# A change to a kernel

A Trainium2 kernel in Tile. Each change is traced through the code before it is run; then its result is given, and at the end why.

## The inputs

From the reference program:

~~~python
D_MODEL = 1024
BATCH = 1
SEQ = 256
DEPTH = 2
RET_HEADS = 4
RET_DK = 256
RET_DV = 512
RET_CHUNK = 128
MLA_HEADS = 8
MLA_NOPE = 128
MLA_ROPE = 64
MLA_V = 128
MLA_Q_RANK = 256
MLA_KV_RANK = 256
ATTN_Q_BLOCK = 128
MOBA_HEADS = 16
MOBA_DH = D_MODEL // MOBA_HEADS
MOBA_BLOCK = 256
MOBA_TOPK = 3
MOBA_Q_CHUNK = 32
ROPE_THETA = 10000.0
LN_EPS = 1e-5
RMS_EPS = 1e-6
NEG = -1e30
DN_ALPHA = (2.0 * DEPTH) ** 0.25
DN_BETA = (8.0 * DEPTH) ** -0.25
N_EVEN = (DEPTH + 1) // 2
N_ODD = DEPTH // 2
RET_W = RET_HEADS * RET_DV
MLA_W = MLA_HEADS * MLA_V
MOBA_W = MOBA_HEADS * MOBA_DH
EVEN_SPLITS = (RET_HEADS * RET_DK, RET_HEADS * RET_DK, RET_W, RET_W,
               MLA_Q_RANK, MLA_KV_RANK, MLA_ROPE, MLA_W)
EVEN_IN = sum(EVEN_SPLITS)
ODD_SPLITS = (MOBA_W, MOBA_W, MOBA_W, MOBA_W)
ODD_IN = sum(ODD_SPLITS)
kernel_name = "hybrid_retention_mla_moba_deepnorm"
_drawn_inputs = setup_inputs
def setup_inputs(seed: int = 0) -> dict:
    key = jax.random.key(seed)
    ks = jax.random.split(key, 16)
    f32 = jnp.float32
    nrm = lambda k, shape, fan_in, gain=1.0: jax.random.normal(k, shape, f32) * (gain * fan_in ** -0.5)
    x = jax.random.normal(ks[0], (BATCH, SEQ, D_MODEL), f32)
    offs = jax.random.randint(ks[1], (BATCH, 1), 0, 1024, dtype=jnp.int32)
    positions = (offs + jnp.arange(SEQ, dtype=jnp.int32)[None, :]).astype(jnp.int32)
    return {
        "x": x,
        "positions": positions,
        "w_in_even": nrm(ks[2], (N_EVEN, D_MODEL, EVEN_IN), D_MODEL),
        "q_norm_even": 1.0 + 0.02 * jax.random.normal(ks[3], (N_EVEN, MLA_Q_RANK), f32),
        "w_uq_even": nrm(ks[4], (N_EVEN, MLA_Q_RANK, MLA_HEADS * (MLA_NOPE + MLA_ROPE)), MLA_Q_RANK),
        "kv_norm_even": 1.0 + 0.02 * jax.random.normal(ks[5], (N_EVEN, MLA_KV_RANK), f32),
        "w_ukv_even": nrm(ks[6], (N_EVEN, MLA_KV_RANK, MLA_HEADS * (MLA_NOPE + MLA_V)), MLA_KV_RANK),
        "w_out_even": nrm(ks[7], (N_EVEN, RET_W + MLA_W, D_MODEL), RET_W + MLA_W, DN_BETA),
        "w_in_odd": nrm(ks[8], (N_ODD, D_MODEL, ODD_IN), D_MODEL),
        "w_out_odd": nrm(ks[9], (N_ODD, MOBA_W, D_MODEL), MOBA_W, DN_BETA),
        "ln_g": 1.0 + 0.02 * jax.random.normal(ks[10], (DEPTH, D_MODEL), f32),
        "ln_b": 0.02 * jax.random.normal(ks[11], (DEPTH, D_MODEL), f32),
    }
def setup_inputs(seed=0):
    import zlib
    import numpy as np
    out = dict(_drawn_inputs(seed))
    spreads = {}
    factors = {'q_norm_even': 8.0, 'w_uq_even': 2.955, 'kv_norm_even': 8.0}
    for name, (base, spread) in spreads.items():
        noise = np.random.default_rng([zlib.crc32(name.encode()), seed]).standard_normal(out[name].shape)
        drawn = base * np.exp(spread * noise) if base else spread * noise
        out[name] = __import__('jax').numpy.asarray(drawn.astype(out[name].dtype))
    for name, factor in factors.items():
        out[name] = (out[name] * factor).astype(out[name].dtype)
    return out
~~~

## The kernel

This version passes the check below. Parts that the changes do not touch are left out, as marked.

~~~python
import math
from contextlib import ExitStack
import numpy as np
import concourse.bass as bass
import concourse.tile as tile
from concourse import mybir
from concourse._compat import with_exitstack
F32 = mybir.dt.float32
F32R = mybir.dt.float32r
BF16 = mybir.dt.bfloat16
I32 = mybir.dt.int32
AF = mybir.ActivationFunctionType
OP = mybir.AluOpType
AX = mybir.AxisListType
P = 128
S = 256
NT = S // P
DM = 1024
KD = DM // P
RH, RDK, RDV = 4, 256, 512
MH, MN, MR, MV = 8, 128, 64, 128
CH, CD = 16, 64
LN_EPS = 1e-5
RMS_EPS = 1e-6
ALPHA = 4.0 ** 0.25
# ... lines 26 to 32 stand in the diff
CPT = 3, 3, 4, 5
MRG = 1, 2, 2, 6
CSC = 3, 3, 3, 3
CAV = 4, 4, 4, 1
MSC = 2, 2, 2, 2
MPT = 5, 4, 3, 3
MAV = 3, 1, 3, 3
# ... lines 40 to 100 stand in the diff
    parts, n = [], 0
    def add(name, a):
        nonlocal n
        CST[name] = (n, n + a.shape[1])
        n += a.shape[1]
        parts.append(np.asarray(a, np.float32))
    i = np.arange(P)
    add("ident", np.eye(P))
    add("mask", np.concatenate([np.zeros((P, P)), np.where(i[None, :] <= i[:, None], 0.0, -1e30)], 1))
    inv_r = np.float32(1.0) / np.power(np.float32(THETA), np.linspace(0.0, 1.0, RDK // 2, dtype=np.float32))
    add("inv_r", inv_r.astype(np.float32)[:, None])
    d = np.arange(0, MR, 2, dtype=np.float32) / np.float32(MR)
    inv = np.float32(1.0) / np.power(np.float32(THETA), d)
    add("inv", np.broadcast_to(inv.astype(np.float32)[None, :], (P, MR // 2)))
    q = np.arange(S)
    for h in range(RH):
        rel = (q[None, :] - i[:, None]).astype(np.float64)
        lg = math.log(1.0 - 2.0 ** (-5.0 - h))
        DEC.append(np.where(rel >= 0, np.exp(lg * np.maximum(rel, 0.0)), 0.0) * RDK ** -0.5)
    for name, width in (("gq", 2), ("gkv", 2), ("posn", NT), ("pos", S)):
        CST[name] = (n, n + width)
        n += width
    return np.ascontiguousarray(np.concatenate(parts, 1)), n
# ... lines 124 to 130 stand in the diff
    even = ctx.enter_context(ExitStack())
# ... lines 132 to 138 stand in the diff
        nc.tensor.matmul(o, ca(a[0]), cb(b[0]), start=start, stop=False, skip_group_check=True)
        nc.tensor.matmul(o, ca(a[1]), cb(b[0]), start=False, stop=False, skip_group_check=True)
        state["mm"] = nc.tensor.matmul(o, ca(a[0]), cb(b[1]), start=False, stop=stop, skip_group_check=True)
    def split_to(hi, lo, src):
        done = nc.scalar.activation(hi, src, AF.Copy)
        nc.vector.tensor_tensor(lo, src, hi.bitcast(F32), op=OP.subtract)
        return done
    def split(src, shape, name, pool=None, tag=None, bufs=1):
        pool = pool or wk
        tag = tag or name
        hi = pool.tile(shape, F32R, name=name + "_h", tag=tag + "_h", bufs=bufs)
# ... lines 150 to 164 stand in the diff
        return ks, [t.rearrange("p (k c) -> p k c", c=len(cols)) for t in wsplit(raw, n, tags)]
    def wsplit(raw, n, tags):
        if not tags:
            return split(raw, [P, n], "w", wp, "w", WBUFS)
        hi, lo = [wk.tile([P, n], F32R, name="w_" + t, tag=t) for t in tags]
# ... lines 170 to 178 stand in the diff
                continue
            try:
                with tc.issue_after(state["mm"].ins):
                    wait = next(entry[1])
            except StopIteration:
                todo.remove(entry)
                continue
            entry[0] = state["tick"] + (wait or 1)
            if wait:
                return
    def until(ready):
        while not ready():
            tick()
# ... lines 192 to 197 left out
    idle = wk.tile([P, 512], BF16, name="idle", tag="sd")
    nc.vector.memset(idle, 0.0)
    pidle = at("pidle")
    for _ in range(WARM):
        nc.tensor.matmul(pidle, idle[:, :P], idle, start=True, stop=True)
    xT_hi = cp.tile([P, KD, S], F32R, name="xT_hi")
    xT_lo = cp.tile([P, KD, S], F32R, name="xT_lo")
# ... lines 205 to 211 stand in the diff
    ident = cc("ident")
    mask = cc("mask")
    gqn, gkvn = cc("gq"), cc("gkv")
    posn_i, pos_i = cc("posn").bitcast(I32), cc("pos").bitcast(I32)
    pm = [[(pp, at)[j](f"pm{t}{j}") for j in range(2)] for t in range(NT)]
    xn = [cp.tile([P, DM], F32, name=f"xn{t}") for t in range(NT)]
    homes = [None] * 4 + [n + e for n in ("rqk", "mqk", "rv") for e in ("_h", "_l")]
    first = [fetch("m", 0 if i == 1 else S, homes[i]) for i in range(KD + 1)]
    for i, (raw, n, ks, cols) in enumerate(first):
# ... lines 221 to 230 stand in the diff
            for t in range(NT):
                mm3(pm[t][j][:, :288], x_rows(k), wv, lambda z: z[:, t * P:(t + 1) * P],
                    lambda z: z[:, i2 * 288:(i2 + 1) * 288], start=k == 0, stop=k == KD - 1)
    H2 = MR // 2
# ... lines 235 to 240 left out
    ang = wk.tile([P, 2 * S], F32, name="ang", tag="rot_a")[:, :na]
# ... lines 242 to 265 left out
        nc.scalar.activation(cos, za, AF.Sin, bias=halfpi, scale=-1.0)
    def rope(src, t, nt, nh, dst, tag=None):
# ... lines 268 to 271 left out
        nc.vector.tensor_tensor(v(dst, H2), v(src, H2), c4, op=OP.mult)
        s4 = sinn[:, t:t + nt, :, :].rearrange("p t a d -> p t (a d)")[:, :, None, :].to_broadcast([P, nt, nh, MR])
        nc.vector.tensor_tensor(v(b, MR), v(src, MR), s4, op=OP.mult)
        bv, dv = [z.rearrange("p (n a d) -> p n a d", a=2, d=H2) for z in (b, dst)]
        nc.vector.tensor_tensor(dv, dv, bv[:, :, ::-1, :], op=OP.add)
    def transposed(srcs, n, hi, lo):
        for d in range(0, n, 2):
            pt = at("pt")
            pv = pt.rearrange("p (k s) -> p k s", k=2)
            for t in range(NT):
                for k in range(2):
                    nc.tensor.transpose(pv[:, k, t * P:(t + 1) * P], srcs[t][:, (d + k) * P:(d + k + 1) * P], ident)
            split_to(hi[:, d:d + 2, :], lo[:, d:d + 2, :], pv)
    lat = []
    got_qpe = []
    def latents():
        for j, g in ((0, gqn), (1, gkvn)):
            r = wk.tile([P, NT], F32, name=f"rms{j}")
            for t in range(NT):
                junk = wk.tile([P, 256], F32, name="junk", tag="og")
                nc.scalar.activation(junk, pm[t][j][:, :256], AF.Square, accum_out=r[:, t:t + 1])
            nc.vector.tensor_scalar(r, r, 1.0 / 256, RMS_EPS, op0=OP.mult, op1=OP.add)
            rs = wk.tile([P, NT], F32, name=f"rrms{j}")
            nc.gpsimd.tensor_tensor(rs, r, mhalf, op=OP.pow)
            nt = wk.tile([P, NT, 256], F32, name="latn", tag="rT_h", bufs=2)
            latn = [nt[:, t, :] for t in range(NT)]
            for t in range(NT):
                nc.scalar.activation(latn[t], pm[t][j][:, :256], AF.Copy, scale=rs[:, t:t + 1])
            lat.append((latn, g))
# ... lines 301 to 308 left out
        for j in range(2):
# ... lines 310 to 315 left out
            hi, lo = [z[:, 2 * j:2 * j + 2, :] for z in both]
            for k in range(2):
                nc.scalar.activation(hi[:, k, :], pv[:, k, :], AF.Copy, scale=g[:, k:k + 1])
                nc.vector.scalar_tensor_tensor(lo[:, k, :], pv[:, k, :], g[:, k:k + 1],
                                               hi[:, k, :].bitcast(F32), op0=OP.mult, op1=OP.subtract)
            lat[j] = (hi, lo)
        kds = []
        for t in range(NT):
            kd = wk.tile([P, 2, MR], F32, name="kd", tag="kd", bufs=2)
            rope(mks[t], t, 1, 1, kd[:, 0, :])
            nc.vector.tensor_copy(kd[:, 1, :], kd[:, 0, :])
            kds.append(kd)
        yield LAT2
        pk = at("pk")
        for t in range(NT):
            nc.tensor.transpose(pk[:, t * P:(t + 1) * P], kds[t].rearrange("p a d -> p (a d)"), ident)
        lat.append(split(pk[:, :S], [P, S], "kpe"))
        yield 1
    def block_proj(name, lhs, tiles, nk=KD):
        done = 0
        while done < nk:
            ks, wv = load(name)
            for i, k in enumerate(ks):
                for t in range(NT):
                    mm3(tiles[t], lhs(k), wv, lambda z: z[:, t * P:(t + 1) * P], lambda z: z[:, i, :],
                        start=done == 0, stop=done == nk - 1)
                done += 1
            tick()
    def blockT_proj(name, o):
        ov = o.rearrange("p (c s) -> p c s", c=2)
        for _ in range(2):
            ks, wv = load(name)
            for i, k in enumerate(ks):
                for c in range(2):
                    mm3(ov[:, c, :], wv, x_rows(k), lambda z: z[:, i, c * P:(c + 1) * P], lambda z: z,
                        start=k == 0 and c == 0, stop=k == KD - 1)
            tick()
    def gate(src, shape, name, bufs):
        s = wk.tile(shape, F32, name=name, tag=name, bufs=bufs)
        nc.scalar.activation(s, src, AF.Tanh, scale=0.5)
        nc.vector.scalar_tensor_tensor(s, s, 1.0, src, op0=OP.add, op1=OP.mult)
        return s
    def rstd_of(stats, eps, half):
        mv = wk.tile([P, 2], F32, name="mv", tag="mv", bufs=4)
        nc.vector.bn_aggr(mv, stats)
        r = wk.tile([P, 2], F32, name="rstd", tag="rstd", bufs=4)
        sc = 4.0 if half else 1.0
        nc.vector.tensor_scalar(r[:, 1:2], mv[:, 1:2], eps, sc, op0=OP.add, op1=OP.mult)
        nc.gpsimd.tensor_tensor(r[:, 0:1], r[:, 1:2], mhalf[:, :1], op=OP.pow)
# ... lines 365 to 371 stand in the diff
            ks, wv = load("qk")
            for i, k in enumerate(ks):
                for c in range(4):
                    mm3(v4[c // 2][:, c % 2, :], wv, x_rows(k), lambda z: z[:, i, c * P:(c + 1) * P],
                        lambda z: z, start=k == 0 and c % 2 == 0, stop=k == KD - 1)
            tick()
        qkT = []
        both = [wk.tile([P, 4, S], F32R, name="rqk_" + e, tag="rqk_" + e) for e in "hl"]
        for n, p in enumerate(v4):
            a = wk.tile([P, 2, S], F32, name="rot_a", tag="rot_a")
            b = wk.tile([P, 2, S], F32, name="rot_b", tag="rot_b")
            nc.vector.tensor_tensor(a, p, cosr[:, None, :].to_broadcast([P, 2, S]), op=OP.mult)
            nc.vector.tensor_tensor(b, p, sinr, op=OP.mult)
            nc.vector.tensor_tensor(a, a, b[:, ::-1, :], op=OP.add)
# ... lines 386 to 392 stand in the diff
                mm3(pst[:, :S], kT, qT, lambda z: z[:, c, :P], lambda z: z[:, c, :], start=c == 0, stop=c == 1)
# ... lines 394 to 435 stand in the diff
        vl = wk.tile([P, NT, RDV], F32R, name="rv_l", tag="rv_l")
# ... lines 437 to 447 stand in the diff
        nm = wk.tile([P, 2, nh], F32, name=tag + "_m", tag=tag + "_m", bufs=3)
        sm = wk.tile([P, 2, nh], F32, name=tag + "_s", tag=tag + "_s", bufs=3)
# ... lines 450 to 456 stand in the diff
                nc.scalar.activation(prob[:, j, a:b], neg[:, :b - a], AF.Exp, bias=nm[:, i, j:j + 1], scale=-1.0,
                                     accum_out=sm[:, i, j:j + 1])
        rinv = wk.tile([P, 2, nh], F32, name=tag + "_i", tag=tag + "_i", bufs=3)
        nc.vector.tensor_scalar(sm, sm, 2.0, None, op0=OP.mult)
        nc.vector.reciprocal(rinv, sm)
        for j in range(nh):
            for i, (a, b) in enumerate(parts):
                nc.scalar.activation(prob[:, j, a:b], prob[:, j, a:b], AF.Copy, scale=rinv[:, i, j:j + 1])
        return prob
    def causal_scores(o, q, k):
        for t, a, n in ((0, 0, P), (1, P, S)):
            mm3(o[:, a:a + n], q, k, lambda y: y[:, t * P:(t + 1) * P], lambda y: y[:, :n], start=t == 0)
# ... lines 469 to 483 left out
    def rotary_queries():
        _, wv = load("uqr")
        pr = [pp("pr") for t in range(NT)]
        for t in range(NT):
            for k in range(2):
                mm3(pr[t], lat[0], wv, lambda z: z[:, k, t * P:(t + 1) * P], lambda z: z[:, k, :],
                    start=k == 0, stop=k == 1)
        qr = []
        for t in range(NT):
            z = wk.tile([P, MH * MR], F32, name="qr", tag="ro", bufs=2)
            rope(pr[t], t, 1, MH, z, "rot_b")
            qr.append(z)
        hi, lo = [wk.tile([P, MH // 2, S], F32R, name="qpe_" + e) for e in "hl"]
        lat.append((hi, lo))
        def later():
            while 3 not in catT:
                yield 0
            transposed(qr, MH // 2, hi, lo)
            got_qpe.append(1)
            yield 1
        add(later(), QR)
        tick()
    def mla(p):
        qlat, kvlat, kpe, qpe = lat
        pg = pp("pmg")
        blockT_proj("mg", pg)
        sg = gate(pg, [P, 512], "mgate", 1)
        both = [wk.tile([P, 4, S], F32R, name="mqk_" + e, tag="mqk_" + e) for e in "hl"]
        def nope(wv, l, n):
            pn = pp("pn")
            pv = pn.rearrange("p (a s) -> p a s", a=2)
            for k in range(2):
                for a in range(2):
                    mm3(pv[:, a, :], wv, l, lambda z: z[:, k, a * P:(a + 1) * P], lambda z: z[:, k, :],
                        start=k == 0 and a == 0, stop=k == 1)
            hi, lo = [z[:, 2 * n:2 * n + 2, :] for z in both]
            split_to(hi, lo, pv)
            return hi, lo
        _, uq = load("uq")
        qn = nope(uq, qlat, 0)
        tick()
        _, ukv = load("ukv")
# ... lines 526 to 533 left out
        def attend():
# ... lines 535 to 539 left out
            paired_scores(sc, [z[:, p, :] for z in qpe], kpe, False)
            prob = softmax(sc, (MN + MR) ** -0.5, "msm", 1)
            yield MPT[p]
            pTs = [prob_T(prob, a, "pT", 2) for a in range(2)]
            yield MAV[p]
            po = at("pom")
            pov = po.rearrange("p (a s) -> p a s", a=2)
            for a in range(2):
                av(pov[:, a, :], pTs[a], v, slice(a * P, (a + 1) * P), start=a == 0)
            og = wk.tile([P, 2, S], F32, name="mog", tag="og")
            nc.vector.tensor_tensor(og, pov, sg.rearrange("p (a s) -> p a s", a=2), op=OP.mult)
            hi, lo = split(og, [P, 2, S], f"mT{p}", tag="mT", bufs=2)
            for i in range(2):
                catT[16 + 2 * p + i] = (hi[:, i, :], lo[:, i, :])
            yield 1
        add(attend(), MSC[p])
    def out_proj(name, ks, src, last, between, pieces, spare=(), nxt=""):
        acc = [[(a, b, (pp if a % 512 == 0 else at)("acc")) for a, b in pieces[t]] for t in range(NT)]
        def part(n, wv, t, cols=None):
            for a, b, o in [cols] if cols else acc[t]:
                mm3(o[:, :b - a], src[ks[n]], wv, lambda z: z[:, t * P:(t + 1) * P],
                    lambda z: z[:, 0, a:b], start=n == 0, stop=n == len(ks) - 1)
        n0 = len(ks) - last
        early = [load(name)[1] for _ in range(3)]
        for t in range(NT):
            for n in range(3):
                until(lambda: ks[n] in src)
                part(n, early[n], t)
                tick()
        for n in range(3, n0):
            _, wv = load(name)
# ... lines 571 to 574 left out
        held = [load(name, spare[i] if i < len(spare) else None)[1] for i in range(last)]
        ahead = [(n, load(n)) for n in nxt]
        for cols in acc[0]:
# ... lines 578 to 583 left out
        for cols in acc[1]:
# ... lines 585 to 589 left out
    def layer_norm(y, acc, alpha, g, b, square, after):
# ... lines 591 to 610 left out
        else:
            st = wk.tile([P, n, 6], F32, name="lst", tag="lst", bufs=2)
# ... lines 613 to 618 left out
        for sl in parts[:2]:
            nc.vector.scalar_tensor_tensor(y[:, sl], y[:, sl], mv[:, 0:1], g[:, sl], op0=OP.subtract, op1=OP.mult)
        for j, sl in enumerate(parts):
            if j > 1:
                nc.vector.scalar_tensor_tensor(y[:, sl], y[:, sl], mv[:, 0:1], g[:, sl], op0=OP.subtract, op1=OP.mult)
            state["normed"] = nc.vector.scalar_tensor_tensor(y[:, sl], y[:, sl], r[:, 0:1], b[:, sl],
                                                             op0=OP.mult, op1=OP.add)
            if after:
                after(j, sl)
    def affine_rows(layer, tags):
        pair = []
        for src, tag in zip((lng, lnb), tags):
            tl = wk.tile([P, DM], F32, name=f"{tag}_ln{layer}", tag=tag)
            nc.scalar.dma_start(tl, bass.AP(tensor=src.tensor, offset=src.offset + layer * DM, ap=[[0, P], [1, DM]]))
# ... lines 633 to 656 stand in the diff
            pt = at("pt")
            pv = pt.rearrange("p (k s) -> p k s", k=4)
            for i in range(4):
                nc.tensor.transpose(pv[:, i, :], xn[t][:, (d + i) * P:(d + i + 1) * P], ident)
            sl = (slice(None), slice(d, d + 4), slice(t * P, (t + 1) * P))
            state["turned"] = split_to(xT_hi[sl], xT_lo[sl], pv)
# ... lines 663 to 669 stand in the diff
    oT = {}
    cost = wk.tile([P, S], F32, name="cost")
    sint = wk.tile([P, 2, S], F32, name="sint")
    four = wk.tile([P, 2, NT, 4, H2], F32, name="four")
    for e, z in enumerate((cosn, sinn[:, :, 0, :])):
        nc.vector.tensor_copy(four[:, e], z[:, :, None, :].to_broadcast([P, NT, 4, H2]))
    def tables():
        pt = at("pt")
# ... lines 678 to 693 left out
    def attend_odd(q, qT, kT, v, got):
        st = {}
        def first():
# ... lines 697 to 703 left out
        def third():
            for d in range(2):
                po = at("poc")
# ... lines 707 to 726 left out
    def value_chunk(i, wv, ks, t):
        for j, k in enumerate(ks):
            mm3(vs[i][t], x_rows(k), wv, lambda z: z[:, t * P:(t + 1) * P], lambda z: z[:, j, :],
                start=k == 0, stop=k == KD - 1)
    for t in range(NT):
        for n, (_, (ks, wv)) in enumerate(held):
            if turns and n == len(held) - 1:
                turns.pop(0)()
                turns.pop(0)()
            value_chunk(n // 4, wv, ks, t)
    tables()
    values = []
# ... lines 739 to 747 stand in the diff
    for i in range(2):
        hi, lo = [wk.tile([P, NT, 512], F32R, name=f"cv{i}_{e}") for e in "hl"]
        for t in range(NT):
            split_to(hi[:, t, :], lo[:, t, :], vs[i][t])
# ... lines 752 to 758 stand in the diff
        nc.vector.tensor_tensor(a, pv, cost[:, None, :].to_broadcast([P, 2, S]), op=OP.mult)
        nc.vector.tensor_tensor(b, pv, sint, op=OP.mult)
        nc.vector.tensor_tensor(a, a, b[:, ::-1, :], op=OP.add)
        return split(a, [P, 2, S], f"c{n}", bufs=2)
    for q in range(4):
        got = {}
# ... lines 765 to 771 stand in the diff
            (nc.sync, nc.scalar, nc.sync)[j].dma_start(out[t * P:(t + 1) * P, cols], xn[t][:, cols])
        if t == 0:
            state.pop("normed")
# ... lines 775 to 787 stand in the diff
def kernel(x, positions, w_in_even, q_norm_even, w_uq_even, kv_norm_even, w_ukv_even,
           w_out_even, w_in_odd, w_out_odd, ln_g, ln_b):
    import concourse.bacc as bacc
    from concourse.bass_utils import run_bass_kernel_spmd
    A = np.asarray
    mats = {"in0": A(w_in_even)[0], "uq": A(w_uq_even)[0], "ukv": A(w_ukv_even)[0], "out0": A(w_out_even)[0],
            "in1": A(w_in_odd)[0], "out1": A(w_out_odd)[0]}
    xs = A(x)[0]
    pos = np.ascontiguousarray(A(positions)[0], np.int32).view(np.float32)
    arrays = {
# ... lines 798 to 815 stand in the diff
~~~

## The check

Each version is built for the chip and then run in the instruction-level simulator with its race detector on. The run must end, and the outputs must be finite and agree with the reference within bounds. A version can fail by a data race, a semaphore race, a deadlock, NaN or inf, wrong values, a read of memory that it has not written, or a refusal by the build. The simulator fills memory that was never written with NaN and refuses most reads of bytes that still belong to an earlier tile. Tile gives a tile its slot at its first write; tiles of one tag take their slots in the order in which the code first writes them, while other ready work may be reordered; a deadlock over slots is found when the kernel is built. The race detector takes semaphore waits and drains, with what follows from them, as order. Queue order serves between TensorE's matmuls and transposes, except in the row-tile case below; on another engine it does not order a compute instruction's write after an earlier compute instruction's read, whatever the distance. It also counts as data races, when nothing orders them, two engines on one PSUM bank and 32-partition quadrant, reads included; two matmuls from different row tiles of one tiling mode into one bank and quadrant; and two Pool instructions in which different Q7 cores both read or both write the same 16 partitions, the cores being counted from each operand's start partition. A wait on an engine's compute instruction covers its earlier compute instructions. Most reads of SBUF or PSUM bytes last written under another tensor's name are refused, padding included.

## Change 1, to the kernel above

~~~diff
--- before.py
+++ after.py
@@ -26,7 +26,8 @@
 THETA = 10000.0
 MAGIC = 12582912.0
 PI_HI = 3.1415925
-WBUFS = 6
+WBUFS = 5
+RAWN = 3
 TAIL = 5
 HOLD = 5
 SCO = 6, 4, 5, 8
@@ -40,61 +41,62 @@
 VAL = 1, 2, 1, 1
 LAT1, LAT2, QR = 5, 1, 7
 WARM = 9
+RATE = 11
+RAWS = tuple(f"r{i}" for i in range(RAWN + 4))
+WRAWS = RAWS[RAWN:]
 OFF = np.cumsum([0, 1024, 1024, 2048, 2048, 256, 256, 64, 1024])
 O_RQ, O_RK, O_RV, O_RG, O_MQ, O_MKV, O_MKR, O_MG = [int(v) for v in OFF[:8]]
 def _r(a, n):
     return list(range(a, a + n))
 def _plan():
-    units = []
+    units = {}
+    def chunk(name, mat, ks, cols):
+        units.setdefault(name, []).append((mat, ks, cols))
     def block(name, mat, cols, ks=_r(0, KD)):
         n = DM // len(cols)
         for i in range(0, len(ks), n):
-            units.append((name, mat, ks[i:i + n], cols))
+            chunk(name, mat, ks[i:i + n], cols)
     mcols = _r(O_MQ, 256) + _r(O_MKR, 32), _r(O_MKV, 256) + _r(O_MKR + 32, 32)
     for k in range(KD):
         for cols in mcols if k == 0 else (mcols[0] + mcols[1],):
-            units.append(("m", "in0", [k], cols))
-    assert len(units) == KD + 1
+            chunk("m", "in0", [k], cols)
     order = []
     for r in range(RH):
         order += _r(4 * r, 4) + _r(16 + 2 * r, 2) if r < RH - 1 else _r(16 + 2 * r, 2) + _r(4 * r, 4)
-    def even_head(h, mid=None):
+    for h in range(RH):
         ev = [h * RDK + 2 * i for i in range(RDK // 2)]
         od = [c + 1 for c in ev]
         block("qk", "in0", [O_RQ + c for c in ev + od] + [O_RK + c for c in ev + od])
-        if mid:
-            mid(h)
-        block("v", "in0", _r(O_RV + h * RDV, RDV))
-        block("g", "in0", _r(O_RG + h * RDV, RDV))
-    def even_pair(h):
+        if h == 0:
+            block("v", "in0", _r(O_RV + h * RDV, RDV))
+            block("g", "in0", _r(O_RG + h * RDV, RDV))
+        else:
+            for j in range(2):
+                for ks in (_r(0, 4), _r(4, 4)):
+                    for o in (O_RV, O_RG):
+                        chunk("w", "in0", ks, _r(o + h * RDV + 256 * j, 256))
         block("mg", "in0", _r(O_MG + 256 * h, 256))
         w = MN + MR
         a, b = 2 * h * w, (2 * h + 1) * w
-        units.append(("uq", "uq", [0, 1], _r(a, MN) + _r(b, MN)))
+        chunk("uq", "uq", [0, 1], _r(a, MN) + _r(b, MN))
         w = MN + MV
         a, b = 2 * h * w, (2 * h + 1) * w
-        units.append(("ukv", "ukv", [0, 1], _r(a, MN) + _r(b, MN) + _r(a + MN, MV) + _r(b + MN, MV)))
-    even_head(0)
-    units.append(("uqr", "uq", [0, 1], sum((_r(h * (MN + MR) + MN, MR) for h in range(MH)), [])))
-    for h in range(RH):
-        if h:
-            even_head(h, even_pair if h == RH - 1 else None)
-        if h == 2:
-            for j in range(2):
-                block("oa", "out0", _r(512 * j, 512), order[:12])
-        if h < RH - 1:
-            even_pair(h)
+        chunk("ukv", "ukv", [0, 1], _r(a, MN) + _r(b, MN) + _r(a + MN, MV) + _r(b + MN, MV))
+    chunk("uqr", "uq", [0, 1], sum((_r(h * (MN + MR) + MN, MR) for h in range(MH)), []))
+    for j in range(2):
+        block("oa", "out0", _r(512 * j, 512), order[:12])
     block("ob", "out0", _r(0, DM), order[12:])
     for i in range(2):
-        block("v", "in1", _r(2 * DM + 512 * i, 512))
+        block("cv", "in1", _r(2 * DM + 512 * i, 512))
     for i in range(4):
         for j, n in enumerate("qk"):
             c = j * DM + 256 * i
-            block(n, "in1", sum((_r(c + CD * a + 32 * e, 32) for e in range(2) for a in range(4)), []))
-        block("g", "in1", _r(3 * DM + 256 * i, 256))
+            block("c" + n, "in1", sum((_r(c + CD * a + 32 * e, 32) for e in range(2) for a in range(4)), []))
+        block("cg", "in1", _r(3 * DM + 256 * i, 256))
     block("o1", "out1", _r(0, DM))
     return units, order
-PLAN, OUT_ORDER = _plan()
+CHUNKS, OUT_ORDER = _plan()
+WORDS = P * (KD * S + sum(len(ks) * len(cols) for u in CHUNKS.values() for _, ks, cols in u))
 CST = {}
 DEC = []
 def _consts():
@@ -124,7 +126,7 @@
 CONSTS, NCST = _consts()
 DECAY = np.ascontiguousarray(np.stack(DEC, 1), np.float32)
 @with_exitstack
-def trunk(ctx, tc, x, lng, lnb, w, cst, dec, out):
+def trunk(ctx, tc, stream, x, xt, lng, lnb, w, cst, dec, out):
     nc = tc.nc
     cp = ctx.enter_context(tc.tile_pool(name="const", bufs=1))
     wp = ctx.enter_context(tc.tile_pool(name="weights", bufs=1))
@@ -132,7 +134,9 @@
     wk = even.enter_context(tc.tile_pool(name="even", bufs=1))
     ps = ctx.enter_context(tc.tile_pool(name="psum", bufs=1, space=bass.MemoryType.PSUM))
     def pp(name):
-        return ps.tile([P, 512], F32, name=name, tag="pp", bufs=4)
+        tags = state["pp"]
+        state["ppn"] += 1
+        return ps.tile([P, 512], F32, name=name, tag=tags[state["ppn"] % len(tags)])
     def at(name):
         return ps.tile([P, 512], F32, name=name, tag="at", bufs=4)
     def mm3(o, a, b, ca, cb, start=False, stop=False):
@@ -150,15 +154,22 @@
         lo = pool.tile(shape, F32R, name=name + "_l", tag=tag + "_l", bufs=bufs)
         split_to(hi, lo, src)
         return hi, lo
-    state = {"u": 0, "off": 0, "tick": 0}
-    def fetch(name, extra=0, home=None):
-        tag, _, ks, cols = PLAN[state["u"]]
-        assert tag == name, (tag, name)
+    state = {"off": 0, "tick": 0, "pp": ("p0", "p1", "p2", "p3"), "ppn": -1, "raw": RAWS, "rawn": -1}
+    left = {n: list(u) for n, u in CHUNKS.items()}
+    at_off = {}
+    def fetch(name, extra=0, home=None, unit=None):
+        mat, ks, cols = unit or left[name].pop(0)
         n = len(ks) * len(cols) + extra
-        raw = wk.tile([P, n], F32, name="raw", tag=home) if home else wp.tile([P, n], F32, name="raw", tag="raw", bufs=4)
-        nc.sync.dma_start(raw, bass.AP(tensor=w.tensor, offset=w.offset + state["off"], ap=[[n, P], [1, n]]))
-        state["u"] += 1
-        state["off"] += n * P
+        if not home:
+            state["rawn"] += 1
+            home = state["raw"][state["rawn"] % len(state["raw"])]
+        raw = wk.tile([P, n], F32, name="raw", tag=home)
+        key = mat, tuple(ks), tuple(cols)
+        if key not in at_off:
+            at_off[key] = state["off"]
+            stream.append((mat, ks, cols, extra))
+            state["off"] += n * P
+        nc.sync.dma_start(raw, bass.AP(tensor=w.tensor, offset=w.offset + at_off[key], ap=[[n, P], [1, n]]))
         return raw, n, ks, cols
     def load(name, tags=None, raw=None):
         raw, n, ks, cols = raw or fetch(name)
@@ -170,9 +181,20 @@
         split_to(hi, lo, raw)
         return hi, lo
     todo = []
+    wino_steps = []
     def add(task, wait=1):
         todo.append([state["tick"] + wait, task])
     def tick():
+        slot()
+        state["due"] = state.get("due", 0) + RATE
+        while state["due"] >= 10:
+            state["due"] -= 10
+            if wino_steps:
+                if next(wino_steps[0], None) is None:
+                    wino_steps.pop(0)
+                else:
+                    slot()
+    def slot():
         state["tick"] += 1
         for entry in list(todo):
             if entry[0] > state["tick"]:
@@ -205,7 +227,6 @@
     def x_rows(k):
         return xT_hi[:, k, :], xT_lo[:, k, :]
     cs = cp.tile([P, NCST], F32, name="cs")
-    decay = wk.tile([P, RH, S], F32, name="decay", tag="decay")
     def cc(name):
         a, b = CST[name]
         return cs[:, a:b]
@@ -221,10 +242,9 @@
         k = ks[0]
         if i != 1:
             at_act = split_to(xT_hi[:, k, :], xT_lo[:, k, :], raw[:, :S])
-            for at_k, dst, src in ((2, cs, cst), (4, decay, dec)):
-                if k == at_k:
-                    with tc.issue_after(at_act.ins):
-                        nc.scalar.dma_start(dst, src)
+            if k == 2:
+                with tc.issue_after(at_act.ins):
+                    nc.scalar.dma_start(cs, cst)
         wv = wsplit(raw[:, n - len(cols):], len(cols), None)
         for i2 in range(len(cols) // 288):
             j = max(i2, int(i == 1))
@@ -365,7 +385,9 @@
         nc.vector.scalar_tensor_tensor(r[:, 1:2], mv[:, 0:1], -1.0, r[:, 0:1], op0=OP.mult, op1=OP.mult)
         return r
     catT = {}
-    def retention(h, mid=None):
+    def retention(h, got):
+        decay = wk.tile([P, S], F32, name="decay", tag="decay")
+        nc.scalar.dma_start(decay, dec[:, h, :])
         pq, pkk = pp("pq"), pp("pkk")
         v4 = [z.rearrange("p (c s) -> p c s", c=2) for z in (pq, pkk)]
         for _ in range(KD // 2):
@@ -386,7 +408,6 @@
             qkT.append([z[:, 2 * n:2 * n + 2, :] for z in both])
             split_to(*qkT[n], a)
         qT, kT = qkT
-        got = {}
         def scores():
             pst = at("pst")
             for c in range(2):
@@ -394,42 +415,41 @@
             for c in range(2):
                 mm3(pst[:, S:S + P], kT, qT, lambda z: z[:, c, P:], lambda z: z[:, c, P:], stop=c == 1)
             sd = wk.tile([P, S + P], F32, name="sd", tag="sd")
-            nc.vector.tensor_tensor(sd[:, :S], pst[:, :S], decay[:, h, :], op=OP.mult)
-            nc.vector.tensor_tensor(sd[:, S:], pst[:, S:S + P], decay[:, h, :P], op=OP.mult)
+            nc.vector.tensor_tensor(sd[:, :S], pst[:, :S], decay, op=OP.mult)
+            nc.vector.tensor_tensor(sd[:, S:], pst[:, S:S + P], decay[:, :P], op=OP.mult)
             got["sT"] = split(sd, [P, S + P], "sT")
             yield 1
-        def values():
-            while "v" not in got or "sT" not in got:
-                yield 0
-            sT, v = got["sT"], got["v"]
-            po = [at("po") for t in range(NT)]
-            mm3(po[0], sT, v[0], lambda z: z[:, :P], lambda z: z, start=True, stop=True)
-            mm3(po[1], sT, v[0], lambda z: z[:, P:S], lambda z: z, start=True)
-            mm3(po[1], sT, v[1], lambda z: z[:, S:], lambda z: z, stop=True)
-            got["o"] = []
-            for t in range(NT):
-                st = wk.tile([P, 6], F32, name="st", tag="st", bufs=2)
-                nc.vector.bn_stats(st, po[t])
-                r = rstd_of(st, LN_EPS, True)
-                o = wk.tile([P, RDV], F32, name="ro", tag="ro", bufs=2)
-                state["late"] = nc.scalar.activation(o, po[t], AF.Identity, scale=r[:, 0:1], bias=r[:, 1:2])
-                got["o"].append(o)
-            yield 1
-        def merge():
-            while "o" not in got:
-                yield 0
-            for t in range(NT):
-                nc.vector.tensor_tensor(got["o"][t], got["o"][t], got["g"][t], op=OP.mult)
-            yield MRG[h]
-            hi = wk.tile([P, 4, S], F32R, name=f"rT{h}_h", tag="rT_h", bufs=2)
-            lo = wk.tile([P, 4, S], F32R, name=f"rT{h}_l", tag="rT_l", bufs=2)
-            transposed(got["o"], 4, hi, lo)
-            for i in range(4):
-                catT[4 * h + i] = (hi[:, i, :], lo[:, i, :])
-            yield 1
         add(scores(), SCO[h])
-        if mid:
-            mid(h)
+    def values(h, got):
+        while "v" not in got or "sT" not in got:
+            yield 0
+        sT, v = got["sT"], got["v"]
+        po = [at("po") for t in range(NT)]
+        mm3(po[0], sT, v[0], lambda z: z[:, :P], lambda z: z, start=True, stop=True)
+        mm3(po[1], sT, v[0], lambda z: z[:, P:S], lambda z: z, start=True)
+        mm3(po[1], sT, v[1], lambda z: z[:, S:], lambda z: z, stop=True)
+        got["o"] = []
+        for t in range(NT):
+            st = wk.tile([P, 6], F32, name="st", tag="st", bufs=2)
+            nc.vector.bn_stats(st, po[t])
+            r = rstd_of(st, LN_EPS, True)
+            o = wk.tile([P, RDV], F32, name="ro", tag="ro", bufs=2)
+            nc.scalar.activation(o, po[t], AF.Identity, scale=r[:, 0:1], bias=r[:, 1:2])
+            got["o"].append(o)
+        yield 1
+    def merge(h, got):
+        while "o" not in got:
+            yield 0
+        for t in range(NT):
+            nc.vector.tensor_tensor(got["o"][t], got["o"][t], got["g"][t], op=OP.mult)
+        yield MRG[h]
+        hi = wk.tile([P, 4, S], F32R, name=f"rT{h}_h", tag="rT_h", bufs=2)
+        lo = wk.tile([P, 4, S], F32R, name=f"rT{h}_l", tag="rT_l", bufs=2)
+        transposed(got["o"], 4, hi, lo)
+        for i in range(4):
+            catT[4 * h + i] = (hi[:, i, :], lo[:, i, :])
+        yield 1
+    def values_gate(h, got):
         pvv = [pp("pv") for t in range(NT)]
         block_proj("v", x_rows, pvv)
         vh = wk.tile([P, NT, RDV], F32R, name="rv_h", tag="rv_h")
@@ -437,11 +457,100 @@
         for t in range(NT):
             split_to(vh[:, t, :], vl[:, t, :], pvv[t])
         got["v"] = [(vh[:, t, :], vl[:, t, :]) for t in range(NT)]
-        add(values(), VAL[h])
+        add(values(h, got), VAL[h])
         pg = [pp("pg") for t in range(NT)]
         block_proj("g", x_rows, pg)
         got["g"] = [gate(pg[t], [P, RDV], "rgate", 2) for t in range(NT)]
-        add(merge())
+        add(merge(h, got))
+    def x_sums():
+        halves = []
+        for j in range(2):
+            r = wk.tile([P, 4, S], F32, name="xraw", tag="mqk_" + "hl"[j])
+            nc.sync.dma_start(r, xt[:, 4 * j:4 * j + 4, :])
+            halves.append(r)
+        a = [[halves[j][:, :, t * P:(t + 1) * P] for j in range(2)] for t in range(NT)]
+        tmp = [wk.tile([P, 2, 4, P], F32, name="xsum", tag="rT_l", bufs=2) for _ in range(2)]
+        s1, s3, mz, ms4 = [tmp[i // 2][:, i % 2] for i in range(4)]
+        nc.vector.tensor_tensor(s1, a[1][0], a[1][1], op=OP.subtract)
+        nc.vector.tensor_tensor(s3, a[0][0], a[1][0], op=OP.subtract)
+        nc.vector.tensor_tensor(mz, s1, a[0][0], op=OP.subtract)
+        nc.vector.tensor_tensor(ms4, mz, a[0][1], op=OP.add)
+        out = []
+        for i, z in enumerate(tmp):
+            hi, lo = [wk.tile([P, 2, 4, P], F32R, name=f"xs{i}_{e}", tag=f"xs{i}_{e}") for e in "hl"]
+            split_to(hi, lo, z)
+            out += [(hi[:, n], lo[:, n]) for n in range(2)]
+        return out
+    def wino(h, got):
+        s1, s3, mz, ms4 = sums
+        xa = [[[z[:, 4 * j:4 * j + 4, t * P:(t + 1) * P] for z in (xT_hi, xT_lo)] for j in range(2)] for t in range(NT)]
+        vh = wk.tile([P, NT, RDV], F32R, name="rv_h", tag="rv_h")
+        vl = wk.tile([P, NT, RDV], F32R, name="rv_l", tag="rv_l")
+        g = [wk.tile([P, RDV], F32, name="rgate", tag="rgate", bufs=2) for t in range(NT)]
+        def product(o, xs, b, first, last):
+            hi, lo = [z.rearrange("p (k c) -> p k c", c=256) for z in wsplit(b, DM, None)]
+            for k in range(4):
+                mm3(o, xs, (hi, lo), lambda z: z[:, k, :], lambda z: z[:, k, :],
+                    start=first and k == 0, stop=last and k == 3)
+        def plus(dst, src):
+            nc.vector.tensor_tensor(dst, dst, src, op=OP.add)
+        for j in range(2):
+            sl = slice(256 * j, 256 * j + 256)
+            units = left["w"][:4]
+            del left["w"][:4]
+            raws = [None] * 5
+            def get(i):
+                state["wrn"] = state.get("wrn", -1) + 1
+                raws[i] = fetch("w", home=WRAWS[state["wrn"] % len(WRAWS)], unit=units[min(i, 3)])[0]
+            pa = ps.tile([P, 512], F32, name="pwa", tag="p2")
+            pe = ps.tile([P, 512], F32, name="pwe", tag="p3")
+            oa, of, oe = pa[:, :256], pa[:, 256:], pe[:, :256]
+            get(0)
+            product(oa, xa[0][0], raws[0], True, False)
+            yield 1
+            get(2)
+            product(of, xa[0][1], raws[2], False, True)
+            get(1)
+            get(3)
+            plus(raws[0], raws[1])
+            vt = wk.tile([P, 256], F32, name="vt", tag="vt")
+            c11 = wk.tile([P, 256], F32, name="c11", tag="c11")
+            nc.scalar.activation(c11, of, AF.Copy)
+            nc.vector.tensor_tensor(vt, oa, c11, op=OP.add)
+            split_to(vh[:, 0, sl], vl[:, 0, sl], vt)
+            plus(raws[1], raws[3])
+            plus(raws[3], raws[0])
+            yield 1
+            product(oa, mz, raws[3], False, False)
+            u2 = wk.tile([P, 256], F32, name="u2", tag="u2")
+            nc.scalar.activation(u2, oa, AF.Copy)
+            plus(raws[2], raws[3])
+            yield 1
+            product(oe, s1, raws[0], True, False)
+            ec = wk.tile([P, 256], F32, name="ec", tag="c11")
+            nc.scalar.activation(ec, oe, AF.Copy)
+            yield 1
+            product(oa, s3, raws[1], False, False)
+            nc.vector.tensor_tensor(g[1][:, sl], ec, oa, op=OP.subtract)
+            yield 1
+            product(oa, xa[1][1], raws[2], False, True)
+            split_to(vh[:, 1, sl], vl[:, 1, sl], oa)
+            if j:
+                got["v"] = [(vh[:, t, :], vl[:, t, :]) for t in range(NT)]
+                add(values(h, got), VAL[h])
+            yield 1
+            get(4)
+            product(oe, ms4, raws[4], False, True)
+            nc.vector.tensor_tensor(g[0][:, sl], oe, u2, op=OP.subtract)
+            if not j:
+                yield 1
+        for t in range(NT):
+            z = wk.tile([P, RDV], F32, name="gt", tag="rot_a")
+            nc.scalar.activation(z, g[t], AF.Tanh, scale=0.5)
+            nc.vector.scalar_tensor_tensor(g[t], z, 1.0, g[t], op0=OP.add, op1=OP.mult)
+        got["g"] = g
+        add(merge(h, got))
+        yield 1
     def softmax(sc, scale, tag, pb):
         nh = len(sc)
         prob = wk.tile([P, nh, 3 * P], F32, name="prob", tag="prob", bufs=pb)
@@ -450,7 +559,7 @@
         parts = ((0, P), (P, P + S))
         for j in range(nh):
             for i, (a, b) in enumerate(parts):
-                neg = wk.tile([P, S], F32, name="neg", tag="neg", bufs=4)
+                neg = wk.tile([P, S], F32, name="neg", tag="neg", bufs=2)
                 nc.vector.tensor_tensor_reduce(out=neg[:, :b - a], in0=sc[j][:, a:b], in1=mask[:, S - b + a:],
                                                scale=-scale, scalar=3e38, op0=OP.add, op1=OP.min,
                                                accum_out=nm[:, i, j:j + 1])
@@ -633,24 +742,33 @@
             pair.append(tl)
         return pair
     add(latents())
-    for h in range(RH):
-        retention(h, mla if h == RH - 1 else None)
-        if h == 2:
-            with tc.issue_after(state["late"].ins):
-                for t in range(NT):
-                    nc.scalar.dma_start(xn[t], x[t * P:(t + 1) * P, :])
-            for j in range(2):
-                sl = slice(j * 512, (j + 1) * 512)
-                pa = [pp("pa") for t in range(NT)]
-                block_proj("oa", lambda k: catT[k], pa, 12)
-                for t in range(NT):
-                    nc.vector.scalar_tensor_tensor(xn[t][:, sl], xn[t][:, sl], ALPHA, pa[t],
-                                                   op0=OP.mult, op1=OP.add)
-        if h == 0:
-            rotary_queries()
-        if h < RH - 1:
-            mla(h)
-    rows = affine_rows(0, ("decay", "rv_h"))
+    heads = [{} for _ in range(RH)]
+    retention(0, heads[0])
+    sums = x_sums()
+    values_gate(0, heads[0])
+    rotary_queries()
+    state["pp"], state["raw"] = ("p0", "p1"), RAWS[:RAWN]
+    wino_steps += [wino(h, heads[h]) for h in range(1, RH)]
+    mla(0)
+    retention(1, heads[1])
+    mla(1)
+    retention(2, heads[2])
+    mla(2)
+    for t in range(NT):
+        nc.scalar.dma_start(xn[t], x[t * P:(t + 1) * P, :])
+    for j in range(2):
+        sl = slice(j * 512, (j + 1) * 512)
+        pa = [pp("pa") for t in range(NT)]
+        block_proj("oa", lambda k: catT[k], pa, 12)
+        for t in range(NT):
+            nc.vector.scalar_tensor_tensor(xn[t][:, sl], xn[t][:, sl], ALPHA, pa[t], op0=OP.mult, op1=OP.add)
+        if not j:
+            retention(3, heads[3])
+    mla(3)
+    while wino_steps:
+        tick()
+    state["pp"], state["raw"] = ("p0", "p1", "p2", "p3"), RAWS
+    rows = affine_rows(0, ("rv_l", "rv_h"))
     def after_even(t, acc):
         def turn(j):
             d = 4 * j
@@ -663,7 +781,7 @@
         layer_norm(xn[t], acc, 1.0, *rows, False, None)
         return [lambda: turn(0), lambda: turn(1)]
     held, turns = out_proj("ob", OUT_ORDER[12:], catT, TAIL, after_even, [((0, 512), (512, 1024))] * 2,
-             [[n + e for e in ("_h", "_l")] for n in ("rqk", "mqk", "lat", "qpe")], "v" * HOLD)
+             [[n + e for e in ("_h", "_l")] for n in ("rqk", "mqk", "lat", "qpe")], ["cv"] * HOLD)
     even.close()
     wk = ctx.enter_context(tc.tile_pool(name="odd", bufs=1))
     rows = affine_rows(1, ("lng", "lnb"))
@@ -739,9 +857,9 @@
     for n in range(len(held), 8):
         if "turned" in state:
             with tc.issue_after(state.pop("turned").ins):
-                ks, wv = load("v")
+                ks, wv = load("cv")
         else:
-            ks, wv = load("v")
+            ks, wv = load("cv")
         for t in range(NT):
             value_chunk(n // 4, wv, ks, t)
         tick()
@@ -752,7 +870,7 @@
         values.append((hi, lo))
     def rotated(n):
         pj = pp("pj")
-        blockT_proj(n, pj)
+        blockT_proj("c" + n, pj)
         pv = pj.rearrange("p (c s) -> p c s", c=2)
         a = wk.tile([P, 2, S], F32, name="rot_a", tag="rot_a")
         b = wk.tile([P, 2, S], F32, name="rot_b", tag="rot_b")
@@ -765,7 +883,7 @@
         qT, kT = rotated("q"), rotated("k")
         add(attend_odd(q, qT, kT, values[q // 2], got), CSC[q])
         pg = pp("pg")
-        blockT_proj("g", pg)
+        blockT_proj("cg", pg)
         got["g"] = gate(pg, [P, 512], "cgate", 2)
     def after_odd(t, acc):
         def store(j, cols):
@@ -775,13 +893,13 @@
         layer_norm(xn[t], acc, ALPHA, *rows, t == 0, store)
     out_proj("o1", _r(0, 8), oT, TAIL, after_odd,
              (((0, 512), (512, 1024)), ((0, 512), (512, 768), (768, 1024))))
-    assert state["u"] == len(PLAN)
-def _pack(mats, xt):
+    assert state["off"] == WORDS and not any(left.values())
+def _pack(mats, xt, stream):
     out = []
-    for u, (name, m, ks, cols) in enumerate(PLAN):
+    for m, ks, cols, extra in stream:
         a = mats[m].reshape(-1, P, mats[m].shape[1])
         a = a[ks][:, :, cols].transpose(1, 0, 2).reshape(P, -1)
-        if name == "m" and u != 1:
+        if extra:
             a = np.concatenate([xt[ks[0]], a], 1)
         out.append(a.reshape(-1))
     return np.concatenate(out)
@@ -798,18 +916,20 @@
         "x": np.ascontiguousarray(xs),
         "lng": np.ascontiguousarray(A(ln_g)),
         "lnb": np.ascontiguousarray(A(ln_b)),
-        "w": _pack(mats, xs.T.reshape(KD, P, S)),
+        "xt": np.ascontiguousarray(xs.T.reshape(KD, P, S).transpose(1, 0, 2)),
         "cst": np.concatenate([CONSTS, A(q_norm_even)[0].reshape(2, P).T, A(kv_norm_even)[0].reshape(2, P).T,
                                pos.reshape(NT, P).T, np.broadcast_to(pos, (P, S))], 1),
         "dec": DECAY,
     }
-    nc = bacc.Bacc("TRN2", target_bir_lowering=False, num_devices=1)
-    args = {}
+    nc = bacc.Bacc("TRN2", target_bir_lowering=False, num_devices=1, dynamic_dma_scratch_size=1024)
+    args = {"w": nc.dram_tensor("w", (WORDS,), F32, kind="ExternalInput").ap()}
+    stream = []
     for n, a in arrays.items():
         args[n] = nc.dram_tensor(n, a.shape, mybir.dt.from_np(a.dtype), kind="ExternalInput").ap()
     args["out"] = nc.dram_tensor("out", (S, DM), F32, kind="ExternalOutput").ap()
     with tile.TileContext(nc, schedule_with_timeline_sim=True) as tc:
         with tc.manual_schedule(engines={mybir.EngineType.PE}):
-            trunk(tc, **args)
+            trunk(tc, stream, **args)
+    arrays["w"] = _pack(mats, xs.T.reshape(KD, P, S), stream)
     r = run_bass_kernel_spmd(nc, [arrays], core_ids=[0])
     return r.results[0]["out"].reshape(1, S, DM)
~~~

### Trace

1. The diff, in order.
- `WBUFS` goes from 6 to 5. `RAWN`, `RATE`, `RAWS` (r0..r6) and `WRAWS` (r3..r6) are new.
- `_plan` becomes a dict of chunks with `w` chunks for heads 1 to 3. `WORDS` is new.
- `trunk` takes `stream` and `xt`. `pp` cycles tags p0..p3. `fetch` uses `wk` tags and records offsets.
- `tick` also drives `wino_steps`. `decay` becomes [P, S] per head.
- `retention` loses its value/gate part. `values`, `merge`, `values_gate`, `x_sums` and `wino` are separate.
- `neg` goes to 2 buffers. The main order changes, and so do the row tags, the `cv/cq/ck/cg` names, `_pack` and the DMA scratch size.

2. Stream bookkeeping. Do offsets match the packed data? `at_off[key]` is assigned and `stream` appended together, and `_pack` walks `stream`. `get(4)` uses `units[min(4,3)]`, whose key exists, so it rereads original chunk 3. Each `w` chunk adds 4*256 columns once. `extra` is S for 8 of 9 `m` fetches, giving `KD * S` in `WORDS`. For `v`, `g`, head 0 consumes the four chunks listed. Three wino heads times two halves take 24 `w` chunks, matching 3*2*4. The final assert holds.

3. Algebra. Chunks are B11 (0), B12 (1), B21 (2), B22 (3), with V first and G second. `s1`=A21-A22, `s3`=A11-A21, `mz`=s1-A11, `ms4`=mz+A12.
- `vt` = A11B11 + A12B21, the value rows of t=0.
- After the `plus` calls: raw0=B11+B12, raw1=B12+B22, raw3=B11+B12+B22, raw2=B21+raw3.
- `u2` = A11B11+mz·raw3.
- `g[1]` = s1·raw0 - (u2+s3·raw1). The A11 terms cancel; A21 leaves B12 and A22 leaves B22.
- `oa` finally: A21 leaves B11 and A22 leaves B21, with A11 gone.
- `g[0]` = s1·raw0+ms4·B22-u2 = A11B12+A12B22.
All four are right, and sums of a few normal draws cost little precision.

4. PSUM bits. `oa` starts with `start=True` at k=0 and clears the p2 bank. `of` never starts: its columns have clear bits, so k=0 overwrites and k=1..3 add. Later `oa` products add onto set bits. `oe` starts p3 with s1 and adds ms4 later. The Trainium skill (PSUM) says engine reads change no bits and allows a synchronised read of a partial sum. `c11` (ScalarE) feeds `vt` (VectorE), so their reads of p2 are ordered; `split_to` orders its two reads through `hi`. PE against readers in a bank is ordered by the bank tracking.

5. Raw slots in wino. First half: raw0 r3, raw2 r4, raw1 r5, raw3 r6, raw4 r3, after the last use of raw0 in the `s1` product. Second half: r4, r5, r6, r3, r4. The r4 reuse by `get(0)` follows the A22 product. Each predecessor's readers are traced earlier, so no cycle forms.

6. Tag banks. p0..p3 plus four `at` make 8 banks. After `rotary_queries`, `pp` uses p0,p1 only; `pq/pkk`, two `pa`, and single `pg/pn` fit. Four accumulators of `out_proj` come after the four tags return.

7. Can wino(h+1) overwrite `rv_h` or `rgate` before the readers of head h are traced? wino has 14 yielding steps. In wino(1), step 13 adds `values(1)` with wait 2 slots; step 14 adds `merge`. Each step is followed by `slot()`, and ordinary ticks add more. wino(2) writes `vh` on step 16, after two or more slots. `sT` for head 1 comes 4 slots after `retention(1)`, around tick 10, while step 13 falls near tick 12. Heads 2 and 3 have wider margins (retention near ticks 16 and 30, v ready near 25 and 37). The readers are traced first.

8. `catT` before `oa`: the first 12 of `order` are heads 0 and 1 with MLA pairs 0 and 1. `block_proj` has no `until`, so a missing key would stop the build. Head 1 merges near tick 15, and `oa` begins near tick 20; pair 1 was queued in `mla(1)`, with about 17 slots for MSC+MPT+MAV=2+4+1. The omitted body of `attend` has no printed longer wait.

9. rT and mT have two buffers. `merge(2)` may be traced between the two `oa` halves, while head 0's rT is needed by `oa` j=1. Is that a cycle? The transposes fill two `at` banks, and `split_to` waits for the rT slot. PE goes on: `scores(3)` needs one `at`, wino uses p2/p3, `oa` uses p0/p1. None needs merge(2)'s result, so `oa` j=1 ends and frees rT. `values(3)`, needing two `at`, arrives at about tick 37, after `oa`. `attend` of pair 2 waits likewise for mT only after its `po` is read; it holds `og`, which pair 3 needs after `oa`. Delays, not a cycle.

10. `WBUFS` 5 with TAIL 5 and HOLD 5. In `ob`, four held loads take spare tags and one takes `w`; five `cv` loads follow, six in five slots. The fifth `cv` split waits for held[4], whose readers are the accumulations in the same call. PE reaches `cv` matmuls only afterwards, and other ready ScalarE/VectorE work may pass. The omitted lines 578 to 589 are not seen to use `ahead`. In `o1` five held fit exactly once the three early ones are used.

11. Names and writers. `x_sums` reads `xt` via `xraw` in mqk tags, fp32 4 KiB, splits into xs tags, then mqk is released. `decay` is loaded per head before `scores`. `rows` in `rv_l/rv_h` (4 KiB) waits for values(3). `xn` is loaded whole before its read. `w` is declared first and filled by name after the build. No DMA is issued from gpsimd in printed lines, so the small scratch has no visible user.

12. Space: additions are raws 28, xs 16, vt/c11/u2 3 KiB; removals are old raw 16, w 8, decay 3, neg 2, scratch 15. The net is about 3 KiB. The total cannot be formed from printed lines.

13. Weighing. The algebra, bits and bookkeeping close. The riskiest new access is the fifth `cv` tile against held[4]; it closes because `for cols in acc[0]` and `acc[1]` do not read it. Slot pressure and space remain the residual risks. The forecast is a pass.

Verdict before the run: it passes the check (chance of passing: 77 in 100).

### Result

The version deadlocked.

~~~text
DeadlockException: Deadlock detected!
Tile raw_1184 (needed by I-1185, InstDMACopy from kernel.py::172) is waiting for a slot of tag 'r3' of pool 'even' (bufs=1); all of that tag's slots are held by raw_813.
Tile raw_1205 (needed by I-1206, InstDMACopy from kernel.py::172) is waiting for a slot of tag 'r4' of pool 'even' (bufs=1); all of that tag's slots are held by raw_861.
Tile raw_1269 (needed by I-1270, InstDMACopy from kernel.py::172) is waiting for a slot of tag 'r5' of pool 'even' (bufs=1); all of that tag's slots are held by raw_879.
Tile raw_1287 (needed by I-1288, InstDMACopy from kernel.py::172) is waiting for a slot of tag 'r6' of pool 'even' (bufs=1); all of that tag's slots are held by raw_881.
Tile decay_1552 (needed by I-1553, InstDMACopy from kernel.py::390) is waiting for a slot of tag 'decay' (without tag= or offset=, a tile's tag is its name) of pool 'even' (bufs=1); all of that tag's slots are held by decay_1007.
Tile raw_1154 (needed by I-1155, InstDMACopy from kernel.py::172) is waiting for a slot of tag 'r2' of pool 'even' (bufs=1); all of that tag's slots are held by raw_951.
Tile raw_1239 (needed by I-1240, InstDMACopy from kernel.py::172) is waiting for a slot of tag 'r0' of pool 'even' (bufs=1); all of that tag's slots are held by raw_1011.
Tile pmg_760 (needed by I-767, InstMatmult from kernel.py::143) is waiting for a slot of tag 'p0' of pool 'psum' (bufs=1); all of that tag's slots are held by pr_732.
Tile qr_746 (needed by I-748, InstTensorTensor from kernel.py::292) is waiting for a slot of tag 'ro' of pool 'even' (bufs=2); all of that tag's slots are held by ro_690, ro_700.
Tile w_h_918 (needed by I-920, InstActivation from kernel.py::147) is waiting for a slot of tag 'w_h' (without tag= or offset=, a tile's tag is its name) of pool 'weights' (bufs=5); all of that tag's slots are held by w_h_763, w_h_815, w_h_833, w_h_863, w_h_899.
[cut]
~~~

## Trying a fix

`qr_746` waits for `ro`, held by `ro_690` and `ro_700`, which are free only after the transposes of `merge(0)`. Until `rope` writes `qr`, `pr_732` keeps `p0`, and `pmg_760` wants `p0`. PE keeps traced order: the first `mg` matmuls (I-767) precede the `tick()` that traces those transposes. That closes the cycle. The `w_h`, `r0`, `r2` to `r6` and `decay` lines name later work; the message is cut. The change's rotating `pp` tag set it off: two `pm`, `pq`, `pkk`, two `pv` and two `pg` precede `pr`, so `pr` gets p0, p1 and `pmg` p0. The old shared tag could use any free bank. A repair must keep `pr` out of p0, p1; p2 and p3 serve, since wino's first write follows `merge(0)`.

~~~diff
--- before.py
+++ after.py
@@ -747,4 +747,5 @@
     sums = x_sums()
     values_gate(0, heads[0])
+    state["pp"] = ("p2", "p3")
     rotary_queries()
     state["pp"], state["raw"] = ("p0", "p1"), RAWS[:RAWN]
~~~

`pr` now waits only for the two `pg` gates, and `pmg` only for a `pv` split, so PE reaches the transposes of `merge(0)`. `pwa` then waits for `pr` on p2, but is traced after those transposes. No tick or tile is added. A similar wait, `mgate` against the second `pn`, seems to have about five slots of margin. The unprinted parts of `mla` and the space total remain risks; a pass is likely. Chance of passing: 72 in 100.

The patched version passed the check.

The run confirms that moving `pr` to p2 and p3 breaks the ring; the patched version was not run on a chip. The patch cures the fault and adds no tick or tile. The try's "must" was too strong: a tag of its own for `qr`, or a `tick()` before `mla(0)` that traces the transposes of `merge(0)`, would also break this ring; neither was run. The forecast's two "only" hold for banks alone: both products also need split weights, and `pr` the latents. `mgate` against the second `pn` still rests on an unenforced margin, and the line that makes that `pn` is left out.

## Why change 1 failed

The rule is that a tile's first write waits for the last use of the slot's previous holder, and `manual_schedule` keeps PE in traced order. A TensorE instruction therefore must not wait on a chain that holds a TensorE instruction traced behind it. Before the change, `tag="pp", bufs=4` protected these lines: `pmg` could take a slot that `pv` or `pg` had already given back.

On a chip. The build stops while the instructions are being ordered, so no program exists and nothing reaches a chip.

The trace in hindsight. Step 6 went wrong: "After `rotary_queries`, `pp` uses p0,p1 only; `pq/pkk`, two `pa`, and single `pg/pn` fit." It counted tiles but never took the modulus at the switch, nor asked what the outgoing `pr` tiles needed before release. Printed lines show it: `qr` has `tag="ro", bufs=2`, the same tag as both `ro` tiles, and `merge` yields before its transposes while `blockT_proj` issues matmuls before its first `tick()`.

Step 7 treated readers traced first as enough and checked `rv_h` and `rgate` but not `ro`. For TensorE the question is also whether an earlier queued instruction waits on a later one.

Step 9 called `merge(2)` between the `oa` halves "Delays, not a cycle". It did not count the `at` banks of pair 2's `attend`, so its argument was incomplete. The patched version keeps that order of calls and passed, so the conclusion stands.

To carry over. When a shared tag is split into fixed tags, work out for each tile which tile holds its slot before it, above all where the rotation changes. Follow what frees that holder. Where a TensorE instruction kept in traced order waits on it, directly or through other work, check that no step of that chain is a TensorE instruction traced behind the waiting one.
